# A change to a kernel

A Trainium2 kernel in Tile. Each change is traced through the code before it is run; then its result is given, and at the end why.

## The inputs

From the reference program:

~~~python
D_MODEL = 2048
BATCH = 1
SEQ = 256
DEPTH = 1
ATT_HEADS = 16
ATT_KV_HEADS = 2
HEAD_DIM = 64
ATT_WIDTH = ATT_HEADS * HEAD_DIM
KV_WIDTH = ATT_KV_HEADS * HEAD_DIM
GROUP = ATT_HEADS // ATT_KV_HEADS
WINDOW = 128
BLOCK = 128
ROT_DIM = HEAD_DIM // 4
ROPE_THETA = 500000.0
HG_HEADS = 8
HG_EXPAND = 128
HG_HEAD_V = 128
HG_F_WIDTH = HG_HEADS * HG_EXPAND
HG_V_WIDTH = HG_HEADS * HG_HEAD_V
CHUNK = 64
N_LB = DEPTH + 1
FFN_HIDDEN = ((8 * D_MODEL // 3 + 255) // 256) * 256
N_MOD = 6
IN_COLS = ATT_WIDTH + 2 * KV_WIDTH + 2 * HG_F_WIDTH + 2 * HG_V_WIDTH + 2 * D_MODEL
EPS = 1e-6
DEPTH_2 = 2
N_MIXERS = 2
GRID_W = 64
N_META = 16
NORM_EPS = 1e-6
ATTN_HEADS = 16
ATTN_KV_HEADS = 8
ATTN_GROUP = ATTN_HEADS // ATTN_KV_HEADS
ATTN_HEAD_DIM = 128
ATTN_WIDTH = ATTN_HEADS * ATTN_HEAD_DIM
ATTN_KV_WIDTH = ATTN_KV_HEADS * ATTN_HEAD_DIM
ATTN_IN = 2 * ATTN_WIDTH + 2 * ATTN_KV_WIDTH
Q_BLOCK = 128
ROPE_THETA_2 = 10000.0
ROPE_AXIS_DIM = ATTN_HEAD_DIM // 2
GLA_HEADS = 4
def setup_inputs(seed=0):
    out = dict(first_inputs(seed))
    for name, value in second_inputs(seed + 1).items():
        if name != "x":
            out[name + "_2"] = value
    return out
def setup_inputs(seed=0):
    import zlib
    import numpy as np
    out = dict(_drawn_inputs(seed))
    spreads = {}
    factors = {'hg_lower_bounds': 2.785,
     'attn_q_norm_2': 8.0,
     'attn_k_norm_2': 8.0,
     'gla_o_norm_2': 26.086,
     'post_norm_2': 2.746}
    for name, (base, spread) in spreads.items():
        noise = np.random.default_rng([zlib.crc32(name.encode()), seed]).standard_normal(out[name].shape)
        drawn = base * np.exp(spread * noise) if base else spread * noise
        out[name] = __import__('jax').numpy.asarray(drawn.astype(out[name].dtype))
    for name, factor in factors.items():
        out[name] = (out[name] * factor).astype(out[name].dtype)
    return out
~~~

## The kernel

This version passes the check below. Parts that the changes do not touch are left out, as marked.

~~~python
from contextlib import ExitStack
import concourse.bass as bass
import concourse.tile as tile
from concourse import mybir
from concourse._compat import with_exitstack
F32 = mybir.dt.float32
F32R = mybir.dt.float32r
I32 = mybir.dt.int32
U8 = mybir.dt.uint8
AF = mybir.ActivationFunctionType
ALU = mybir.AluOpType
AX = mybir.AxisListType
PSUM = bass.MemoryType.PSUM
D = 2048
S = 256
# ... lines 16 to 21 left out
KG = [2, 2, 4, 4, 4]
G1 = 28
GF = 6
# ... lines 25 to 31 stand in the diff
NRAW = 5
NHOLD = 5
NSPLIT = 3
AHEAD = 3.0
# ... lines 36 to 38 left out
HOP = dict(pe=0.2, dve=0.1, act=0.3)
# ... lines 40 to 43 left out
for _name, _w in [("c", 16), ("bada", 96), ("gpm", 16), ("gqm", 16), ("gpf", 16), ("gqf", 16),
                  ("hglb", 16), ("hgn", 1), ("pre", 32), ("post", 32), ("qn", 1), ("kn", 1),
# ... lines 46 to 51 left out
for _name, _w in [("ident", 128), ("ones", 128), ("perm1", 128), ("cos2", T2),
                  ("sin2", T2), ("invf", 1), ("esel", 15)]:
# ... lines 54 to 60 left out
def _plan(a):
# ... lines 62 to 70 left out
    for gi, gn in enumerate(FGROUPS):
# ... lines 72 to 83 left out
class Clock:
    def __init__(self):
        self.t = dict(pe=0.0, dve=0.0, act=0.0, dma=0.0)
        self.uses = {}
        self.end = 0.0
        self.table = None
# ... lines 90 to 120 stand in the diff
    def __init__(self, engine, clock, key, cost):
        self.engine, self.clock, self.key, self.cost = engine, clock, key, cost
    def __getattr__(self, name):
        f = getattr(self.engine, name)
        def issue(*args, **kw):
            aps = [(i == 0, v) for i, v in enumerate(args)] + [
# ... lines 127 to 134 left out
            if self.key == "act":
                sets = TABLES.get(kw.get("func"))
                if sets and self.clock.table not in sets:
                    self.clock.table = sets[0]
                    cost += 1.28
            self.clock.issue(self.key, cost, outs, ins)
# ... lines 141 to 144 left out
def body(ctx, tc, a, out, dbg=None):
    nc = tc.nc
    ctx.enter_context(tc.manual_schedule())
    cst = ctx.enter_context(tc.tile_pool(name="cst", bufs=1))
# ... lines 149 to 153 left out
    t1p = ctx.enter_context(tc.tile_pool(name="t1p", bufs=NT1))
    t2p = ctx.enter_context(tc.tile_pool(name="t2p", bufs=NT2))
    ps = ctx.enter_context(tc.tile_pool(name="ps", bufs=8, space=PSUM))
    rings = {}
    def taken(pool, n, tile):
        r = rings.setdefault(pool, [])
        r.append(tile.tensor.name)
        if len(r) > n:
            clock.follow(r[-1], r[-1 - n])
        return tile
    def bank(name):
        return ps.tile([128, 512], F32, tag="b", name=name)
    def slot(name, dt=F32):
# ... lines 167 to 169 left out
    def tiles(name, n, T, dt=F32):
# ... lines 171 to 180 left out
    def t1(name="t1", T=S):
        return t1p.tile([128, T2], F32, tag="t", name=name)[:, :T]
# ... lines 183 to 187 left out
    clock = Clock()
    TE = Timed(nc.tensor, clock, "pe", lambda n, kw: n / 2400.0 * (
        4.0 if "lhsT" in kw and kw["lhsT"].dtype == F32 else 1.0) + 0.0025 if n > 16 else 0.11)
    VE = Timed(nc.vector, clock, "dve", lambda n, kw: max(0.07 + n / 960.0, 0.13))
    SE = Timed(nc.scalar, clock, "act", lambda n, kw: 0.1 + n / 1200.0)
    SY = Timed(nc.sync, clock, "dma", lambda n, kw: n * 512 / 390e3)
# ... lines 194 to 196 left out
    act = SE.activation
    def dump(name, ap):
        if dbg and name in dbg:
            SY.dma_start(out=dbg[name], in_=ap)
# ... lines 201 to 206 left out
    def load_x():
        t = slot("x")
        SY.dma_start(out=t, in_=a["xt"][len(x) // 4])
        xs.append(t)
# ... lines 211 to 213 left out
    def V(name, i=0, n=1):
        o, w = _VCOLS[name]
        return vec[:, o + i:o + i + n]
    def C(name, i=0, n=None):
        o, w = _FCOLS[name]
        n = w - i if n is None else n
        return fc[:, o + i:o + i + n]
    ident = C("ident")
    ones = C("ones")
# ... lines 223 to 229 left out
    r2 = cst.tile([128, T2], F32, name="r2")
    plan = _plan(a)
    raws, splits = {}, {}
    ptr = dict(dma=0, hi=0, lo=0, use=0)
    def raw_tile(name):
        return taken("raw", NRAW, wraw.tile([128, CW], F32, tag="raw", name=name))
    def dma_chunks(upto):
        while ptr["dma"] < min(upto, len(plan)):
# ... lines 238 to 242 left out
    def split_hi(upto):
        while ptr["hi"] < min(upto, len(plan)):
            i = ptr["hi"]
# ... lines 246 to 248 left out
            SE.copy(wh[:, :n], raws[i][:, :n])
            splits[i] = [wh, None]
            ptr["hi"] += 1
    def split_lo(upto):
        while ptr["lo"] < min(upto, len(plan)):
            i = ptr["lo"]
# ... lines 255 to 260 left out
            ptr["lo"] += 1
# ... lines 262 to 272 left out
    def mm3(o, wh, wl, xh, xl, first, last, skip=False):
        kw = dict(skip_group_check=True) if skip else {}
        TE.matmul(o, lhsT=wh, rhs=xh, start=first, stop=False, **kw)
        TE.matmul(o, lhsT=wh, rhs=xl, start=False, stop=False, **kw)
        TE.matmul(o, lhsT=wl, rhs=xh, start=False, stop=last, **kw)
# ... lines 278 to 284 stand in the diff
            next(item[1])
        except StopIteration:
            bg.remove(item)
        item[2] = clock.end
    def bg_step(forced=0.0, width=14):
        t = clock.t
        end = t["pe"]
        most = max(end + AHEAD, t["dve"] + forced) if forced else end + AHEAD
        ready = lambda: t["dve"] < most and (forced or t["act"] < end + AHEADA)
        for _ in range(1 if forced else PASSES):
            for item in list(bg)[:width]:
# ... lines 296 to 305 left out
    done = set()
    def until(*keys):
        while any(k not in done for k in keys):
            yield 0.0
    held = dict(n=0, most=NHOLD)
    def acquire(n):
        while held["n"] + n > held["most"]:
# ... lines 313 to 316 left out
    def settle(cond):
        while not cond():
            bg_step(2.0)
# ... lines 320 to 326 stand in the diff
            wh, wl = next_chunk()
            for kk in range(kc):
                ks = slice(kk * 128, (kk + 1) * 128)
                k = k0 + kk
# ... lines 331 to 337 stand in the diff
        ts(out=t.bitcast(I32), in0=v.bitcast(I32), scalar1=1, scalar2=None,
           op0=ALU.arith_shift_right)
# ... lines 340 to 358 left out
    def blocks(T):
        return [(o, min(128, T - o)) for o in range(0, T, 128)]
# ... lines 361 to 368 left out
    def row_sums(st, sq, T, first, last):
        for i, (o, m) in enumerate(blocks(T)):
            TE.matmul(st[:m, i:i + 1], lhsT=sq[:, o:o + m], rhs=ones[:, 0:1],
                             start=(first and i == 0), stop=last, skip_group_check=True)
    def rstd_rows(st, T, width):
        bl = blocks(T)
        n = len(bl)
# ... lines 376 to 381 left out
        for i, (o, m) in enumerate(bl):
            ts(out=dg[:m, i, :m], in0=ident[:m, :m], scalar1=r[:m, i:i + 1], scalar2=None,
               op0=ALU.mult)
        yield 1.3
        rb = bank("rb")
        for i, (o, m) in enumerate(bl):
            TE.matmul(rb[:, o:o + m], lhsT=ones[:m, :], rhs=dg[:m, i, :m], start=True,
                             stop=True)
        return rb
    def rstd_sums(accs, T, width):
        st = bank("st")
        for i, acc in enumerate(accs):
            row_sums(st, acc, T, i == 0, i == len(accs) - 1)
        return rstd_rows(st, T, width)
    def now(gen):
        while True:
            try:
# ... lines 399 to 427 stand in the diff
            SE.copy(hi, t)
        else:
            SE.mul(hi, t, scale)
        yield 0.0
        pair_lo(hi, lo, t, scale)
        yield 0.34
    def pair_lo(hi, lo, t, scale=None):
        if scale is None:
            tt(out=lo, in0=t, in1=hi.bitcast(F32), op=ALU.subtract)
        else:
            stt(out=lo, in0=t, scalar=scale, in1=hi.bitcast(F32), op0=ALU.mult, op1=ALU.subtract)
# ... lines 439 to 442 left out
    def unit_first(j0, g):
# ... lines 444 to 446 left out
        return dict(w=g * 64, view=view, j0=j0, g=g)
    def ada_take():
        return raw_tile("araw")
    def ada_load(take=ada_take):
        if ada_todo:
# ... lines 452 to 456 left out
            ada_raw.append((u, k, raw))
    def ada_use():
        u, k, raw = ada_raw.pop(0)
        w = u["w"]
        if k == 0:
            u["bank"] = bank("ada")
        for i in range(4):
            TE.matmul(u["bank"][32 * i:32 * i + 32, :w],
                             lhsT=V("c", k).to_broadcast([128, 32]),
# ... lines 466 to 468 left out
    def ada_columns(u):
        w = u["w"]
        row = t1("row")
        SE.copy(row[:, :w], u["bank"][:, :w])
        yield 0.0
        tp = bank("adat")
        for q in range(w // 128):
            qs = slice(q * 128, (q + 1) * 128)
            TE.transpose(tp[:, qs], row[:, qs], ident)
# ... lines 478 to 481 left out
        stt(out=gcol[:, 0, j0:j0 + g], in0=modv(1, j0, g), scalar=1.0, in1=V("gpm", j0, g),
# ... lines 483 to 485 left out
    def later_load():
        if later_todo:
# ... lines 488 to 491 left out
            later_raw.append((s, j, half, raw))
    def later_use():
# ... lines 494 to 499 left out
        stt(out=m, in0=m, scalar=ada2[:, 0:1], in1=V("bada", s * KT + j), op0=ALU.add,
            op1=ALU.add)
        g = {2: (1, "gqm", 0.0), 4: (2, "gpf", 1.0), 5: (3, "gqf", 0.0)}.get(s)
        if g is not None:
            stt(out=gcol[:, g[0], j:j + 1], in0=m, scalar=g[2], in1=V(g[1], j), op0=ALU.add,
# ... lines 505 to 531 left out
    R = slice(META, T2)
# ... lines 533 to 537 left out
    def to_tokens(t, dst, key=None):
# ... lines 539 to 631 left out
    def hgrn(g):
# ... lines 633 to 641 left out
        key = slot4("key")
# ... lines 643 to 650 left out
        def own_scores():
            out_ = []
            for pr in range(2):
                sb = bank("hgs")
                for i in range(4):
                    hd, b = pr * 2 + i // 2, i % 2
                    sl = slice(b * 128, (b + 1) * 128)
                    TE.matmul(sb[:, i * 128:(i + 1) * 128], lhsT=key[:, hd, sl],
                                     rhs=q[:, hd, sl], start=True, stop=True)
                out_.append(sb)
            return out_
        def put_own(banks):
            m = uc[:, 448:576].unsqueeze(1).to_broadcast([128, 4, 128])
            for pr, sb in enumerate(banks):
                VE.copy_predicated(S8[:, pr * 4:pr * 4 + 4], m,
                                          sb.rearrange("p (a t) -> p a t", a=4))
        def scores(R, h):
            sb = bank("hgs")
# ... lines 669 to 685 left out
        for lev in range(8):
# ... lines 687 to 689 left out
            Pv, qv, kv = spl(Pg), spl(q), spl(key)
# ... lines 691 to 700 left out
            else:
                SE.copy(Rv[:, :, 0, :], kv[:, :, 0, :])
# ... lines 703 to 709 left out
            if lev:
                tt(out=Rv[:, :, 0, :], in0=Rv[:, :, 0, :], in1=kv[:, :, 0, :], op=ALU.mult)
# ... lines 712 to 715 left out
        sb = bank("hgx")
# ... lines 717 to 719 left out
        SX = key.rearrange("p a t -> p (a t)")[:, :512].rearrange("p (h t) -> p h t", h=4)
        SE.copy(SX, sb.rearrange("p (h t) -> p h t", h=4))
        yield 0.0
        o_ = Pg
        for pr in range(2):
            ob = bank("oh")
# ... lines 726 to 735 left out
            SE.mul(o_[:, pr * 2:pr * 2 + 2], ob.rearrange("p (h t) -> p h t", h=2), 0.5)
        sq = slot4("R")
        act(out=sq, in_=o_, func=AF.Square)
        dump(f"oh{g}", o_)
# ... lines 740 to 748 stand in the diff
                             start=True, stop=True)
            tt(out=o_[:, i], in0=rb[:, :S], in1=o_[:, i], op=ALU.mult)
            yield 0.34
        ohs[g] = o_
        done.add(("hgrn", g))
    ohs = {}
    def hg_gate(hd, t):
        while hd // 4 not in ohs:
# ... lines 757 to 759 left out
        yield from pair(ohh[hd], ohl[hd], t, hgn2)
    def rope1(n, t, dst):
        yield from until("angles")
        pq = bank("pq")
        TE.matmul(pq[:, :S], lhsT=C("perm1"), rhs=t, start=True, stop=True)
        u = t1()
# ... lines 766 to 768 left out
        done.add(("rope", n))
        yield 1.0
    def evac_rope1(n, p):
        t = t1()
        SE.copy(t, p)
        spawn(rope1(n, t, qr[n] if n < 8 else kr), "rope")
    def evac_av(n, p):
        t = t1()
        SE.copy(t, p)
        spawn(to_tokens(t, vat.rearrange("p (b d) -> p b d", b=2), "vat"), "rope")
    att = dict(live=0, done=0)
    def two(name, tb):
        if tb:
            return t2(name, 2, 256)
        return t1(name).rearrange("p (a t) -> p a t", a=2)
    def attend1(g, jq):
        yield from until("vat", ("rope", 8), ("rope", 2 * jq), ("rope", 2 * jq + 1))
        while att["live"] >= 2:
            yield 0.0
        att["live"] += 1
        yield from acquire(2)
        p0 = slice(64 * g, 64 * g + 64)
        sk = V("sink", g * 8 + jq * 2, 2)
        scs = []
        for tb in range(2):
            w = 128 * (tb + 1)
            sc = bank("asc")
# ... lines 796 to 802 left out
            scs.append(sc[:, :2 * w].rearrange("p (i w) -> p i w", i=2))
# ... lines 804 to 815 left out
        for tb in range(2):
# ... lines 817 to 820 left out
            pr.append(sv)
# ... lines 822 to 826 left out
        for tb in range(2):
            for i in range(2):
                SE.mul(pr[tb][:, i], pr[tb][:, i], mx[:, tb, i, 5:6])
# ... lines 830 to 865 left out
    for k in range(KT):
        sq = t1()
# ... lines 868 to 900 left out
    for gi, g in enumerate(KG):
# ... lines 902 to 905 left out
        for c in range(nch):
# ... lines 907 to 924 left out
            for i, p in enumerate(banks):
                dst, then = first_place(c * m + i * 2)
                p = p.rearrange("p (a t) -> p a t", a=2)
                if gi == 0:
                    SE.copy(dst, p)
                else:
                    tt(out=dst, in0=p, in1=dst, op=ALU.add)
                if last:
                    spawn(then, "first")
            while not last and steps < min(KT, -(-KT * (c + 1) // (nch - 2))):
# ... lines 935 to 940 left out
            if last:
                bg_step()
                if c == 8:
                    spawn(hgrn(0), "hg")
            if gi == 2:
                if c == 0:
                    later_constants()
                if c == 1:
                    spawn(angles(), "ang")
# ... lines 950 to 953 left out
    spawn(hgrn(1), "hg")
# ... lines 955 to 957 left out
    for g in range(2):
        for jq in range(4):
            spawn(attend1(g, jq), "att")
# ... lines 961 to 963 left out
    def proj(n):
        y2 = []
        for oph, opl in ((oah, oal), (ohh, ohl)):
            wh, wl = next_chunk()
            yb = bank("yp")
# ... lines 969 to 971 left out
            y2.append(yb[:, :S])
            later_chunks()
            if len(y2) == 1:
                ta = t1()
                stt(out=ta, in0=gat[2 * n], scalar=1.0, in1=y2[0], op0=ALU.add, op1=ALU.mult)
                bg_step()
            else:
                tb = t1()
                stt(out=tb, in0=gat[2 * n + 1], scalar=1.0, in1=y2[1], op0=ALU.add, op1=ALU.mult)
                tt(out=ta, in0=ta, in1=tb, op=ALU.add)
                spawn(pair(H1[0](n), H1[1](n), ta, 0.5), "pair")
                bg_step()
    for n in range(28):
        if n == 12:
            settle(lambda: 0 in ohs)
        if n == 20:
            settle(lambda: att["done"] == 8)
        win(evac_gate, n)
    for n in range(8):
        settle(lambda: len(ohs) == 2)
# ... lines 992 to 994 left out
    finish("hg", "att", "rope")
    st_["rate"] = RATES[1]
    for n in range(KT):
        proj(n)
    del x[:], xs[:]
# ... lines 1000 to 1007 stand in the diff
        yield 0.34
    def evac_y(y, accs, T, col):
        def evac(n, p):
            sq = accs[1] if n == KT - 1 else t1("sq", T)
# ... lines 1012 to 1018 stand in the diff
        t = t1("u", T)
        tt(out=t, in0=rb[:, :T], in1=y[k], op=ALU.mult)
# ... lines 1021 to 1025 left out
    def next_layer(y, yacc, Ty, ycol, Tx, xcol, G, T, evac):
        rb = now(rstd_sums(yacc, Ty, D))
        st = bank("xst")
        accs = [bank("wave") for _ in range(G)]
        t0 = T2 - Tx
        def begin(k):
# ... lines 1032 to 1034 left out
            SE.mul(hh[k][:, :Tx], x[k][:, t0:], xcol(k))
            sqs[k] = t1("sq", Tx)
            act(out=sqs[k], in_=x[k][:, t0:], func=AF.Square)
# ... lines 1038 to 1044 left out
        for k in range(KT):
            wh, wl = next_chunk()
            for g in range(G):
                ks = slice(g * 128, (g + 1) * 128)
                mm3(accs[g][:, :T], wh[:, ks], wl[:, ks], hh[k][:, :T], hl[k][:, :T], k == 0,
                    k == KT - 1)
            TE.matmul(st[:, :Tx], lhsT=ones, rhs=sqs.pop(k), start=(k == 0),
# ... lines 1052 to 1055 left out
        def norm():
            sums, spare = small("rs", 4), t1("spare")
            for i, (o, m) in enumerate(blocks(Tx)):
                stt(out=spare[:m, :m], in0=st[:m, o:o + m], scalar=1.0, in1=ident[:m, :m],
# ... lines 1060 to 1068 stand in the diff
    y, yacc = tiles("y", KT, S), [t1("yacc"), t1("yacc")]
    for n in range(KT):
        if n in (2, 5, 8, 11):
            load_x()
        run(KT, H1[0], H1[1], S, evac_y(y, yacc, S, lambda n: gcol[:, 1, n:n + 1]), n)
        if n == KT - 2:
            later_finish()
            spawn(shift_columns(), "y")
    finish("y")
# ... lines 1078 to 1080 left out
    def evac_ff(n, p):
# ... lines 1082 to 1084 left out
        t = t1("t")
        tt(out=t, in0=p[:, :S], in1=r2[:, :S], op=ALU.mult)
        spawn(ff_up(j, t, cc, zz["h"], zz["l"]) if up else ff_gate(j, t, cc), "ff")
        return 0.45
    def ff_gate(j, t, cc):
        m = t1("m")
# ... lines 1091 to 1095 left out
    def ff_up(j, t, cc, zh, zl):
        while j not in ffs:
# ... lines 1098 to 1100 left out
        yield from pair(zh[j], zl[j], t)
    H2 = (lambda k: hh[k][:, :TF]), (lambda k: hl[k][:, :TF])
    y2, yacc2 = tiles("y", KT, S), [t1("yacc"), t1("yacc")]
    def evac_part(gi):
        def evac(n, p):
            if gi == 0:
                SE.copy(y2[n], p)
            else:
                tt(out=y2[n], in0=p, in1=y2[n], op=ALU.add)
            if gi == len(FGROUPS) - 1:
                spawn(y2_sq(n), "y")
            return 0.34 * min(gi, 1)
        return evac
    def y2_sq(n):
        sq = yacc2[1] if n == KT - 1 else t1("sq")
# ... lines 1116 to 1122 stand in the diff
        if gi == 0:
            next_layer(y, yacc, S, None, S, lambda k: gcol[:, 2, k:k + 1], GF, TF, evac_ff)
            dump("x1", x[5])
# ... lines 1126 to 1130 left out
        finish("ff")
# ... lines 1132 to 1135 left out
    finish("y")
    T = T2
    tbs = blocks(T)
    HA = (lambda k: hh[k]), (lambda k: hl[k])
    kk2 = tiles("kk2", 8, T)
    vt2 = [slot(f"vt2{b}")[:, :1024].rearrange("p (h d) -> p h d", h=8) for b in range(3)]
# ... lines 1142 to 1148 stand in the diff
        return t
    def turned(t):
        u = t1("ru", T)
        for i in range(4):
            o, s = 32 * i, 32 * (i ^ 1)
            SY.dma_start(out=u[o:o + 32], in_=t[s:s + 32])
        return u
    def rope2(t, u, dst):
# ... lines 1157 to 1217 stand in the diff
        for b, (o, m) in enumerate(tbs):
            sc = bank("sc2")
            TE.matmul(sc[:m, :T], lhsT=q[:, o:o + m], rhs=kk2[j], start=True, stop=True)
            scs.append(sc)
        for b, (o, m) in enumerate(tbs):
            VE.tensor_reduce(out=mx[:m, b, 0:1], in_=scs[b][:m, :T], axis=AX.X, op=ALU.max)
        for b, (o, m) in enumerate(tbs):
# ... lines 1225 to 1228 left out
        for b, (o, m) in enumerate(tbs):
            pe = t1("pe", T)
            act(out=pe[:m], in_=scs[b][:m, :T], func=AF.Exp, scale=rq[:m, b:b + 1],
# ... lines 1232 to 1237 stand in the diff
        for b, (o, m) in enumerate(tbs):
            ts(out=pts[b][:m], in0=pts[b][:m], scalar1=mx[:m, b, 3:4], scalar2=None, op0=ALU.mult)
        yield 0.9
        pt = slot("pt")[:, :3 * T].rearrange("p (b t) -> p b t", b=3)
        for sb, (so, sn) in enumerate(tbs):
            tp = bank("tp2")
# ... lines 1244 to 1250 stand in the diff
            TE.matmul(ob[:, :T], lhsT=vt2[sb][:sn, j, :], rhs=pt[:sn, sb, :],
                             start=(sb == 0), stop=(sb == 2))
        oo[n] = oos[n]
        SE.copy(oo[n], ob[:, :T])
        if n == 3:
            dump("oo", oo[n])
# ... lines 1257 to 1298 stand in the diff
            evac_y(y, yacc, T, lambda n: V("post", n)), n)
    finish("y")
    HR = (lambda k: hh[k][:, R]), (lambda k: hl[k][:, R])
# ... lines 1302 to 1304 left out
    lr = t1("lr", T)
    gph, gpl = tiles("gph", 16, S, F32R), tiles("gpl", 16, S, F32R)
    fl = lambda t: t.rearrange("p a t -> p (a t)")
    Ns, qks, SSs, vbs, gouts = {}, {}, {}, {}, {}
    def gla_gates(hd):
        if hd:
            yield from until(("gates", hd - 1))
        N = slot("N").rearrange("p (a t) -> p a t", a=4)
        E = slot("E").rearrange("p (a t) -> p a t", a=4)
        for d in range(2):
            for i in range(2):
                zb = bank("z")
# ... lines 1317 to 1319 left out
                b = V("gkb", d * 8 + ci)
# ... lines 1321 to 1328 left out
        if hd == 0:
            dump("gN", N)
        Ns[hd] = N
        done.add(("gates", hd))
        yield 1.2
    def gla_scores(hd):
        while hd not in Ns:
            yield 0.0
        N = Ns.pop(hd)
# ... lines 1338 to 1340 left out
        SE.copy(graw, N[:, 2:4, R])
# ... lines 1342 to 1369 left out
        yield from acquire(2)
        main = bank("gm")
        bk = bank("gb")
# ... lines 1373 to 1384 left out
        for h in (64, 128):
            nb = S // (2 * h)
            halves = lambda t: t.rearrange("p a (n two h) -> p a n two h", two=2, h=h)
            v, gv, qv, kv = (halves(t) for t in (N[:, :, R], graw, q, kx[:, :, R]))
# ... lines 1389 to 1404 left out
            tt(out=Uv[:, 2:4], in0=Uv[:, 2:4], in1=kv[:, :, :, 1, :], op=ALU.mult)
            tt(out=Lv[:, 0:2], in0=Lv[:, 0:2], in1=kv[:, :, :, 0, :], op=ALU.mult)
# ... lines 1407 to 1435 left out
        SE.copy(SS[:, 0:2], main.rearrange("p (a t) -> p a t", a=2))
        yield 0.8
        mt = bank("gmt")
# ... lines 1439 to 1441 left out
        SE.copy(SS[:16, 2], mt[:16, :S])
# ... lines 1443 to 1448 left out
                                          uc[rows, 576:640], bk[rows, blk * 64:blk * 64 + 64])
        SSs[hd] = SS
# ... lines 1451 to 1457 stand in the diff
        cs = slice(n * 128, (n + 1) * 128)
        vt = bank("gv")
        TE.transpose(vt[:, 0:128], t[:, 16:144], ident)
        TE.transpose(vt[:, 128:256], t[:, 144:272], ident)
# ... lines 1462 to 1471 stand in the diff
        for n in range(4):
            ob = bank("go")
# ... lines 1474 to 1476 left out
            TE.matmul(ob[:, :S], lhsT=vM[:, cs], rhs=SS[:16, 2], start=False, stop=True)
            SE.copy(o[:, n], ob[:, :S])
# ... lines 1479 to 1485 stand in the diff
        dump(f"og{hd}", o)
        gouts[hd] = o
        yield 1.4
    def evac_lr(_, p):
        tt(out=lr, in0=p, in1=r2, op=ALU.mult)
        for hd in range(4):
            spawn(gla_gates(hd), "gates")
        return 0.35
    def evac_gqk(i, p):
        hd, n = divmod(i, 4)
# ... lines 1496 to 1500 left out
        if n < 2:
            stt(out=q[:, n], in0=p[:, p.shape[1] - S:], scalar=1.0 / 16, in1=r2[:, R],
                op0=ALU.mult, op1=ALU.mult)
        else:
            tt(out=kx[:, n - 2], in0=p, in1=r2, op=ALU.mult)
        if n == 3:
            spawn(gla_scores(hd), f"gsc{hd}")
        return 0.35
    def evac_gv(i, p):
        hd, n = divmod(i, 4)
        spawn(gla_value(hd, n, scaled("vt", p)), f"go{hd}")
        if n == 3:
            spawn(gla_out(hd), f"go{hd}")
        return 0.35
    def evac_go(n, p):
        spawn(gla_gate(n, scaled("g", p, R)), "gate")
        return 0.35
    def gla_gate(n, g):
        t = t1("gt")
# ... lines 1520 to 1523 left out
        while n // 4 not in gouts:
# ... lines 1525 to 1527 left out
        yield from pair(gph[n], gpl[n], t, gon2[:, n % 4:n % 4 + 1])
    seq3 = [(evac_lr, 0, False)]
    for hd in range(5):
# ... lines 1531 to 1535 left out
    next_layer(y, yacc, T, None, T, lambda k: V("pre", KT + k), G2, T,
               lambda i, p: seq3[i][0](seq3[i][1], p))
    dump("x3", x[5])
# ... lines 1539 to 1542 left out
    finish("gate")
    y, yacc = tiles("y", KT, S), [t1("yacc"), t1("yacc")]
    for n in range(KT):
        run(KT, lambda k: gph[k], lambda k: gpl[k], S,
            evac_y(y, yacc, S, lambda n: V("post", KT + n)), n)
    finish("y")
# ... lines 1549 to 1554 left out
    def sum_x(k):
        sums[k] = bank("sum").rearrange("p (a t) -> p a t", a=2)
        TE.matmul(sums[k], lhsT=ident, rhs=x_pair(k), start=True, stop=False)
# ... lines 1558 to 1562 left out
    for k in range(0, KT, 2):
        u = t2("u")
        tt(out=u, in0=rb, in1=y.two(k), op=ALU.mult)
        if k in sums:
            TE.matmul(sums[k], lhsT=ident, rhs=u, start=False, stop=True)
# ... lines 1568 to 1591 left out
def _layout(inp):
# ... lines 1593 to 1649 left out
    parts = dict(c=col(f["c"][0]), bada=col(f["b_ada"][0]), gpm=col(f["g_pre_mix"][0]),
# ... lines 1651 to 1653 left out
                 qn=col(f["attn_q_norm_2"][0]), kn=col(f["attn_k_norm_2"][0]),
# ... lines 1655 to 1675 left out
    esel = np.zeros((128, 15), f32)
# ... lines 1677 to 1709 left out
~~~

## The check

Each version is built for the chip and then run in the instruction-level simulator with its race detector on. The run must end, and the outputs must be finite and agree with the reference within bounds. A version can fail by a data race, a semaphore race, a deadlock, NaN or inf, wrong values, a read of memory that it has not written, or a refusal by the build. The simulator fills memory that was never written with NaN and refuses most reads of bytes that still belong to an earlier tile. Tile gives a tile its slot at its first write; tiles of one tag take their slots in the order in which the code first writes them, while other ready work may be reordered; a deadlock over slots is found when the kernel is built.

## Change 1, to the kernel above

~~~diff
--- before.py
+++ after.py
@@ -25,7 +25,6 @@
 G2 = 6
 TF = S + 2
 LAG2 = 2
-LIVE2 = 3
 NSLOT = 22
 NT1 = 14
 NT2 = 4
@@ -90,31 +89,32 @@
     @staticmethod
     def span(ap):
         dims = list(ap.ap)
-        lo = ap.offset % dims[0][0] if dims[0][0] else ap.offset
-        return ap.tensor.name, lo, lo + sum((n - 1) * s for s, n in dims[1:]) + 1
+        p, lo = divmod(ap.offset, dims[0][0] or 1 << 30)
+        return (ap.tensor.name, lo, lo + sum((n - 1) * s for s, n in dims[1:]) + 1, p,
+                p + dims[0][1])
     def issue(self, key, cost, outs, ins):
         t = self.t[key]
         spans = [(self.span(o), True) for o in outs] + [(self.span(i), False) for i in ins]
-        for (name, lo, hi), write in spans:
-            for l, h, w, k, end in self.uses.get(name, ()):
-                if l < hi and lo < h and (w or write):
+        for (name, lo, hi, p, q), write in spans:
+            for l, h, w, k, end, a, b in self.uses.get(name, ()):
+                if l < hi and lo < h and a < q and p < b and (w or write):
                     t = max(t, end + (HOP.get(k, 0.0) if k != key else 0.0))
         end = t + cost
         self.t[key] = end
         old = min(self.t["pe"], self.t["dve"], self.t["act"]) - 5.0
         if key == "dma":
             end += 2.0
-        for (name, lo, hi), write in spans:
+        for (name, lo, hi, p, q), write in spans:
             u = [e for e in self.uses.get(name, ())
                  if e[4] > old and not (e[2] == write and e[3] == key and lo <= e[0]
-                                        and e[1] <= hi)]
-            u.append((lo, hi, write, key, end))
+                                        and e[1] <= hi and p <= e[5] and e[6] <= q)]
+            u.append((lo, hi, write, key, end, p, q))
             self.uses[name] = u
         self.end = max(self.end, end)
     def follow(self, tile, before):
         ends = [e[4] for e in self.uses.pop(before, ())]
         if ends:
-            self.uses[tile] = [(0, 1 << 30, True, None, max(ends))]
+            self.uses[tile] = [(0, 1 << 30, True, None, max(ends), 0, 128)]
 TABLES = {AF.Sigmoid: ("sig",), AF.Tanh: ("sig", "exp"), AF.Exp: ("exp",), AF.Ln: ("ln",),
           AF.Sin: ("sin",)}
 class Timed:
@@ -278,7 +278,7 @@
     bg = []
     st_ = dict(quota=0.0, rate=0.0)
     def spawn(gen, name=None):
-        bg.append([name, gen, 0.0])
+        bg.append([name, gen, clock.end])
     def advance(item):
         clock.end = 0.0
         try:
@@ -320,7 +320,21 @@
     def finish(*names):
         while any(b[0] in names for b in bg):
             bg_step(2.0, 8)
+    kept = dict(n=0)
+    needs = {}
+    def keep(n):
+        kept["n"] += n
+    def space(n):
+        while kept["n"] + n > NT1 - 1:
+            yield 0.0
+        keep(n)
+    def room(evac, n):
+        return kept["n"] + (needs[evac](n) if evac in needs else 0) <= NT1 - 1
+    wave = dict(left=0, most=0)
+    done.add("r2")
     def run(nk, hi, lo, T, evac, n):
+        wave["most"] -= 1
+        settle(lambda: wave["left"] <= max(wave["most"], 0))
         acc = bank("acc")
         kc = nk if nk <= 8 else nk // 2
         for k0 in range(0, nk, kc):
@@ -331,7 +345,8 @@
                 mm3(acc[:, :T], wh[:, ks], wl[:, ks], hi(k), lo(k), k == 0, k == nk - 1)
             later_chunks()
             if k0 + kc == nk:
-                finish("norm")
+                settle(lambda: "r2" in done and room(evac, n))
+                clock.end = 0.0
                 evac(n, acc[:, :T])
             bg_step()
     def rsqrt(v, r, t):
@@ -399,29 +414,25 @@
                 next(gen)
             except StopIteration as e:
                 return e.value
-    def rstd_heads(ss, nh, T, back=True):
-        bl = blocks(T)
-        c = t1("rc", T)[:nh]
-        SE.copy(c, ss[:nh, :T])
-        yield 0.0
-        qt = bank("qt")
+    def head_sums(qt, i, nh, sq, T):
+        for b, (o, m) in enumerate(blocks(T)):
+            c = b * nh + i
+            TE.matmul(qt[:m, c:c + 1], lhsT=sq[:, o:o + m], rhs=ones[:, 0:1], start=True,
+                      stop=True)
+    def rstd_tokens(qt, nh, T):
+        n = len(blocks(T)) * nh
         v, r, w = small("hv", 24), small("hr", 24), small("hw", 24)
-        n = len(bl) * nh
         if T % 128:
             VE.memset(v[:, :n], 1.0)
-        for i, (o, m) in enumerate(bl):
-            TE.transpose(qt[:m, i * nh:(i + 1) * nh], c[:, o:o + m], ident[:nh, :nh])
         mean_eps(v, qt, T, nh, 128)
         rsqrt(v[:, :n], r[:, :n], w[:, :n])
-        yield 1.0
-        if not back:
-            return r
+        return r
+    def by_heads(r, nh, T):
         bk = bank("rbk")
-        for i, (o, m) in enumerate(bl):
+        for i, (o, m) in enumerate(blocks(T)):
             TE.transpose(bk[:nh, o:o + m], r[:m, i * nh:(i + 1) * nh], ident[:m, :m])
         c = t1("rc", T)[:nh]
         SE.copy(c, bk[:nh, :T])
-        yield 0.0
         return c
     def pair(hi, lo, t, scale=None):
         if scale is None:
@@ -740,9 +751,11 @@
         yield 0.0
         ss = bank("hgq")
         for i in range(4):
-            TE.matmul(ss[:4, :S], lhsT=C("esel", 7 - i, 4), rhs=sq[:, i], start=(i == 0),
-                             stop=(i == 3))
-        hr = yield from rstd_heads(ss, 4, S)
+            head_sums(ss, i, 4, sq[:, i], S)
+        r = rstd_tokens(ss, 4, S)
+        yield 1.0
+        hr = by_heads(r, 4, S)
+        yield 0.0
         for i in range(4):
             rb = bank("hrb")
             TE.matmul(rb[:, :S], lhsT=ident[:4, i:i + 1].to_broadcast([4, 128]), rhs=hr,
@@ -1000,8 +1013,9 @@
     dump("oah", oah[3].bitcast(F32))
     dump("ohh", ohh[3].bitcast(F32))
     dump("mgh", hh[3][:, :S].bitcast(F32))
-    def add_sq(acc, sq, n):
-        if n == 0:
+    def add_sq(acc, sq):
+        if acc.tensor.name not in done:
+            done.add(acc.tensor.name)
             VE.tensor_copy(acc, sq)
         else:
             tt(out=acc, in0=acc, in1=sq, op=ALU.add)
@@ -1012,7 +1026,7 @@
             act(out=sq, in_=p, func=AF.Square)
             SE.mul(y[n], p, col(n))
             if n < KT - 1:
-                spawn(add_sq(accs[0], sq, n), "y")
+                spawn(add_sq(accs[0], sq), "y")
         return evac
     def residual(rb, y, T, col, k):
         t0 = T2 - T
@@ -1060,9 +1074,16 @@
                     op0=ALU.mult, op1=ALU.mult, accum_out=sums[:m, i:i + 1])
             rx = yield from rstd_rows(sums, Tx, D)
             SE.copy(r2[:, :Tx], rx[:, :Tx])
+            done.add("r2")
             yield 0.0
             for g in range(G):
-                yield evac(g, accs[g][:, :T])
+                while not room(evac, g):
+                    yield 0.0
+                evac(g, accs[g][:, :T])
+                wave["left"] -= 1
+                yield 0.0
+        done.remove("r2")
+        wave.update(left=G, most=G + 1)
         spawn(norm(), "norm")
     finish("pair")
     st_["rate"] = RATES[2]
@@ -1116,7 +1137,7 @@
         act(out=sq, in_=y2[n], func=AF.Square)
         yield 0.0
         if n < KT - 1:
-            yield from add_sq(yacc2[0], sq, n)
+            yield from add_sq(yacc2[0], sq)
     for gi, gn in enumerate(FGROUPS):
         zz["h"], zz["l"] = tiles("zh", gn, S, F32R), tiles("zl", gn, S, F32R)
         n0 = 0
@@ -1142,7 +1163,6 @@
     SC2 = 128.0 ** -0.5
     ssb = {}
     oo = {}
-    oo_ = dict(live=0)
     def scaled(name, p, r=slice(0, T2)):
         t = t1(name, p.shape[1])
         tt(out=t, in0=p, in1=r2[:, r], op=ALU.mult)
@@ -1157,61 +1177,66 @@
         tt(out=u, in0=u, in1=C("sin2"), op=ALU.mult)
         tt(out=t, in0=t, in1=C("cos2"), op=ALU.mult)
         tt(out=dst, in0=t, in1=u, op=ALU.add)
-    def key_head(n, t):
+    def ready_head(p, norm):
+        t = scaled("rt", p)
         sq = t1("sq", T)
         act(out=sq, in_=t, func=AF.Square)
-        SE.mul(t, t, V("kn"))
-        u = turned(t)
+        SE.mul(t, t, norm)
+        return t, sq, turned(t)
+    def key_head(n, t, sq, u):
         yield 0.0
         if n == 0:
             yield from acquire(1)
             ssb["k"] = bank("kss")
-        TE.matmul(ssb["k"][:8, :T], lhsT=C("esel", 7 - n, 8), rhs=sq, start=(n == 0),
-                         stop=(n == 7))
+        while "k" not in ssb:
+            yield 0.0
+        head_sums(ssb["k"], n, 8, sq, T)
         rope2(t, u, kk2[n])
+        keep(-3)
+        done.add(("key", n))
         yield 1.05
         if n < 7:
             return
-        kr_ = yield from rstd_heads(ssb["k"], 8, T)
+        yield from until(*[("key", i) for i in range(8)])
+        r = rstd_tokens(ssb["k"], 8, T)
         release(1)
+        yield 1.0
+        kr_ = by_heads(r, 8, T)
+        yield 0.0
         for i in range(8):
             rb = bank("krb")
             TE.matmul(rb[:, :T], lhsT=ident[:8, i:i + 1].to_broadcast([8, 128]), rhs=kr_,
                              start=True, stop=True)
             tt(out=kk2[i], in0=rb[:, :T], in1=kk2[i], op=ALU.mult)
+            done.add(("kk2", i))
             yield 0.35
     def evac_k2(n, p):
-        t = scaled("rt", p)
-        spawn(key_head(n, t), "kv")
-        return 0.35
+        spawn(key_head(n, *ready_head(p, V("kn"))), "kv")
     def value_head(n, t):
         vt = bank("vt")
         for b, (o, m) in enumerate(tbs):
             TE.transpose(vt[:m, b * 128:(b + 1) * 128], t[:, o:o + m], ident)
         for b, (o, m) in enumerate(tbs):
             SE.copy(vt2[b][:m, n, :], vt[:m, b * 128:(b + 1) * 128])
+        keep(-1)
+        done.add(("v2", n))
         yield 0.0
     def evac_v2(n, p):
         spawn(value_head(n, scaled("rt", p)), "kv")
-        return 0.35
-    def query_head(n, t):
-        sq = t1("sq", T)
-        act(out=sq, in_=t, func=AF.Square)
-        SE.mul(t, t, V("qn"))
-        u = turned(t)
-        yield 0.0
-        ss = bank("qss")
-        TE.matmul(ss[:1, :T], lhsT=ones[:, 0:1], rhs=sq, start=True, stop=True)
+    def query_head(n, t, sq, u):
+        yield 0.0
+        qt = bank("qss")
+        head_sums(qt, 0, 1, sq, T)
         q = t1("q", T)
         rope2(t, u, q)
-        yield 1.05
-        r = yield from rstd_heads(ss, 1, T, back=False)
+        keep(-2)
+        r = rstd_tokens(qt, 1, T)
         rq = small("rq", 3)
         ts(out=rq, in0=r[:, :3], scalar1=SC2, scalar2=None, op0=ALU.mult)
+        yield 1.0
         j, i = n // 2, n % 2
-        while oo_["live"] >= 2:
-            yield 0.0
-        oo_["live"] += 1
+        yield from until(("kk2", j))
+        yield from space(3)
         yield from acquire(3)
         scs = []
         mx = small("mx2", 12).rearrange("p (b c) -> p b c", b=3)
@@ -1232,6 +1257,7 @@
                 bias=mx[:m, b, 1:2], accum_out=mx[:m, b, 2:3])
             pts.append(pe)
         release(3)
+        keep(-1)
         yield 0.0
         for b, (o, m) in enumerate(tbs):
             VE.reciprocal(out=mx[:m, b, 3:4], in_=mx[:m, b, 2:3])
@@ -1244,7 +1270,8 @@
             for b, (o, m) in enumerate(tbs):
                 TE.transpose(tp[:sn, o:o + m], pts[b][:m, so:so + sn], ident[:m, :m])
             SE.copy(pt[:sn, sb, :], tp[:sn, :T])
-        oo_["live"] -= 1
+        keep(-3)
+        yield from until(("v2", j))
         yield 0.0
         ob = bank("o2")
         for sb, (so, sn) in enumerate(tbs):
@@ -1257,42 +1284,44 @@
         yield 0.0
     oos = tiles("oo", 16, T)
     def evac_q2(n, p):
-        settle(lambda: sum(b[0] == "at" for b in bg) < LIVE2)
-        spawn(query_head(n, scaled("rt", p)), "at")
+        spawn(query_head(n, *ready_head(p, V("qn"))), "at")
         return 0.35
     oph, opl = tiles("oph", 16, T, F32R), tiles("opl", 16, T, F32R)
     def evac_g2(n, p):
-        spawn(gate_head(n, scaled("g", p)), "gate")
-        return 0.35
-    def gate_head(n, g):
+        g = scaled("g", p)
         t = t1("gt", T)
         act(out=t, in_=g, func=AF.Tanh, scale=0.5)
+        spawn(gate_head(n, g, t), "gate")
+        return 0.35
+    def gate_head(n, g, t):
         yield 0.0
         stt(out=t, in0=t, scalar=1.0, in1=g, op0=ALU.add, op1=ALU.mult)
+        keep(-1)
         yield 0.35
         while n not in oo:
             yield 0.0
         tt(out=t, in0=t, in1=oo.pop(n), op=ALU.mult)
         yield 0.35
         yield from pair(oph[n], opl[n], t, 0.5)
+        keep(-1)
     seq = [(evac_k2, n) for n in range(8)] + [(evac_v2, n) for n in range(8)]
     for j in range(8 + LAG2):
         if j < 8:
             seq += [(evac_q2, 2 * j), (evac_q2, 2 * j + 1)]
         if j >= LAG2:
             seq += [(evac_g2, 2 * (j - LAG2)), (evac_g2, 2 * (j - LAG2) + 1)]
+    need = {evac_k2: 3, evac_v2: 1, evac_q2: 3, evac_g2: 2}
     def evac_seq(i, p):
         f, n = seq[i]
+        keep(need[f])
         return f(n, p)
+    needs[evac_seq] = lambda i: need[seq[i][0]]
     next_layer(y2, yacc2, S, lambda k: gcol[:, 3, k:k + 1], T, lambda k: V("pre", k), G2, T,
                evac_seq)
     dump("x2", x[5])
     for i in range(G2, len(seq)):
-        if i == 16:
-            finish("kv")
-            dump("kk2", kk2[3])
         run(KT, HA[0], HA[1], T, evac_seq, i)
-    finish("at", "gate")
+    finish("kv", "at", "gate")
     y, yacc = tiles("y", KT, T), [t1("yacc", T), t1("yacc", T)]
     for n in range(KT):
         run(KT, lambda k: oph[k], lambda k: opl[k], T,
@@ -1451,7 +1480,7 @@
         release(2)
         yield 0.6
     def gla_value(hd, n, t):
-        if n == 0:
+        if hd not in vbs:
             vbs[hd] = (slot("vAB")[:, :1024].rearrange("p (a d) -> p a d", a=2),
                        t2("vM", 4, 128)[:16].rearrange("p a t -> p (a t)"))
         vb, vM = vbs[hd]
@@ -1462,10 +1491,12 @@
         TE.transpose(vt[:16, 256:384], t[:, 0:16], ident)
         SE.copy(vb[:, :, cs], vt[:, :256].rearrange("p (a d) -> p a d", a=2))
         SE.copy(vM[:, cs], vt[:16, 256:384])
+        done.add(("value", hd, n))
         yield 0.0
     def gla_out(hd):
         while hd not in SSs:
             yield 0.0
+        yield from until(*[("value", hd, n) for n in range(4)])
         SS, (vv, vM) = SSs.pop(hd), vbs.pop(hd)
         o = slot4("og")
         acc = t1("oacc")
@@ -1479,7 +1510,7 @@
             sq = t1("osq")
             act(out=sq, in_=ob[:, :S], func=AF.Square)
             yield 0.0
-            yield from add_sq(acc, sq, n)
+            yield from add_sq(acc, sq)
         rb = yield from rstd_sums([acc], S, 512)
         for n in range(4):
             tt(out=o[:, n], in0=rb[:, :S], in1=o[:, n], op=ALU.mult)
~~~

### Trace

**Step 1. Hunks in order.**
- `LIVE2` is removed.
- `Clock.span`, `issue` and `follow` gain partition ranges. This is a build-time estimate only.
- `spawn` starts an item at `clock.end`.
- New names: `kept`, `needs`, `keep`, `space`, `room`, `wave`, and `"r2"` in `done`. `run` waits on `wave` and `room` instead of `finish("norm")`.
- `rstd_heads` becomes `head_sums`, `rstd_tokens` and `by_heads`. Sums go straight into PSUM columns, with no `rc` copy and no `qt` transpose.
- `hgrn` uses these, with bank `hgq`.
- `add_sq` keys its first write on `acc.tensor.name`.
- `norm` evacuates wave banks under `room`.
- Key, value, query and gate heads count tag `t` tiles; `oo_` and the `finish("kv")` at i == 16 go.
- `gla_value` and `gla_out` become order-independent.

**Step 2. Clock.** The entry tuple grows from five to seven. `issue` unpacks seven, `follow` writes seven, and `e[4]` is still the end. `divmod(ap.offset, dims[0][0] or 1 << 30)` gives the same `lo` as before. A wrong estimate could only reorder emission; Tile still tracks the accesses. Lines 296-305, the inside of `bg_step`, are left out.

**Step 3. `head_sums` shapes and written bits.** For keys T = 272, so blocks are 128, 128, 16 and nh = 8. Head 0 writes columns 0, 8, 16; head 3 writes 3, 11, 19; head 7 writes 7, 15, 23. Each is `lhsT=sq[:, o:o + m]` [128, m] against `ones[:, 0:1]`, giving [m, 1]. Contraction covers all 128 partitions of a head, so the result is the old sum, already turned.

Does each `start=True` erase earlier columns of `kss`? The Trainium skill's PSUM page says first_mm clears bits over the bank's quadrants, not data. No column accumulates a second matmul, so nothing is lost. `rstd_tokens` reads the layout `i * nh` per block that the old transposes produced. The third block fills 16 partitions only, and `if T % 128: VE.memset(v[:, :n], 1.0)` covers the others, as before. For `hgrn`, nh = 4 and T = 256: columns 0 to 7, all in one step.

**Step 4. Back to rows.** `by_heads` transposes `r[:m, i * nh:(i + 1) * nh]` into `bk[:nh, o:o + m]` and copies to `c`. The operands are those of the removed tail. The first write of `r` is in `rsqrt`, before the yield.

**Step 5. Key heads out of order.** `run` can evacuate k6 as soon as r2 is done, before `norm` reaches k0. Does k6 touch a missing `ssb["k"]`? `while "k" not in ssb` holds it until head 0 acquires. Head 7 waits `until(*[("key", i) for i in range(8)])`, so all 24 columns and eight rope results exist before `rstd_tokens`. Queries wait for `("kk2", j)`, added after the in-place scaling is emitted, and for `("v2", j)` before reading `vt2`. These replace the removed `finish("kv")`.

**Step 6. PSUM banks, eight.** The wave holds 6, plus `xst` and the old `rb`: 8. At the first `run`, `most` goes 7 to 6 and left = 6 passes; `acc` takes the old `rb`'s place because `residual` has finished with it. `norm` reads `st` to the end, then allocates a new `rb`: 6 + acc + rb = 8. After the copy into `r2` that bank frees. At k0, left = 5, acc and `kss` make 7, with one for transients. The second run needs left <= 5, the third <= 4, the eighth 0. Queries hold 3 under `acquire`, against a cap of 5, so with acc and one transient that is at most 7. It fits.

**Step 7. Tag `t`, 14 slots.** Key: `rt`, `sq`, `ru` = 3, returned by `keep(-3)` after their last read. Query: 3; `q` is created when `sq` has been read by `head_sums`, so still 3. Then -2, +3 for `pe`, -1 after the scores consumed `q`, -3 after the transposes: net 0. Value: 1, -1. Gate: 2, -1 once `g` is read, -1 after `pair`. The cap is 13; the uncounted `rc` of the key normalisation makes 14, exactly the pool. `spare` and `sqs` are dead by the first evacuation, and the next `yacc` is first written after `finish`.

**Step 8. Can the counters lock?** `space(3)` needs kept <= 10. A lock needs 11 idle `q` and gate tiles with no query past `space`. Keys and values only return tiles. Queries are spawned ahead of their gates (LAG2 = 2), and a ready front query takes its three whenever kept <= 10. A run is about 48 matmuls of 272 columns, some 5.5 us, and a backlog of 11 looks remote. It is not excluded by a printed line.

**Step 9. Other pools.** More queries than three may now hold `rq` from `small`. That pool's depth is in left-out lines. `pt` lives from the transposes to `o2`, and score work is serialised by `acquire(3)`, so few overlap.

**Step 10. `add_sq` names.** If two `yacc` tiles shared a name, the second layer's first sum would read unwritten bytes. `taken` and `follow` in the clock match tiles by `tensor.name` across reuses of one `name`, which makes sense only if names are distinct. The naming code itself is not printed.

**Step 11. GLA and r2.** Run 1 may evacuate a later value before n = 0: `if hd not in vbs` allocates, and `gla_out` waits for four `("value", hd, n)`. `gla_scores` still follows n == 3, though lines 1531-1535 are left out. `done.remove("r2")` follows an earlier add each time, and `run` waits for the new add, so `scaled` never reads an old `r2`.

**Step 12. Weighing.** No certain fault was found. The riskiest new access is k6 or k7 reaching `kss` early, closed by `while "k" not in ssb` and the `until` over eight keys. Residual risks, in order: a slot lock through `small` or the counters, then the tile-name key. The forecast is a pass.

Verdict before the run: it passes the check (chance of passing: 75 in 100).

### Result

The version passed the check.

## Why change 1 passed

A near version deadlocked:

~~~text
DeadlockException: Deadlock detected!
Tile ru_18985 (needed by I-18986, InstDMACopy from kernel.py::141) is waiting for a slot of tag 't' of pool 't1p' (bufs=14); all of that tag's slots are held by rt_18867, rt_18877, rt_18893, rt_18909, rt_18980, ru_18872, ru_18882, ru_18898, ru_18914, sq_18869, sq_18879, sq_18895, sq_18911, sq_18982.
If the tiles on a line above must be live at the same time, raise bufs= for their tag or give some of them another tag.
  line 1702, in kernel: with _tile.TileContext(nc) as tc:
~~~

From that version to this one (the hunks that bear on the fault; 21 others are left out):

~~~diff
--- before.py
+++ after.py
@@ -321,5 +321,19 @@
         while any(b[0] in names for b in bg):
             bg_step(2.0, 8)
+    kept = dict(n=0)
+    needs = {}
+    def keep(n):
+        kept["n"] += n
+    def space(n):
+        while kept["n"] + n > NT1 - 1:
+            yield 0.0
+        keep(n)
+    def room(evac, n):
+        return kept["n"] + (needs[evac](n) if evac in needs else 0) <= NT1 - 1
+    wave = dict(left=0, most=0)
+    done.add("r2")
     def run(nk, hi, lo, T, evac, n):
+        wave["most"] -= 1
+        settle(lambda: wave["left"] <= max(wave["most"], 0))
         acc = bank("acc")
         kc = nk if nk <= 8 else nk // 2
@@ -332,5 +346,6 @@
             later_chunks()
             if k0 + kc == nk:
-                finish("norm")
+                settle(lambda: "r2" in done and room(evac, n))
+                clock.end = 0.0
                 evac(n, acc[:, :T])
             bg_step()
@@ -1059,7 +1075,14 @@
             rx = yield from rstd_rows(sums, Tx, D)
             SE.copy(r2[:, :Tx], rx[:, :Tx])
+            done.add("r2")
             yield 0.0
             for g in range(G):
-                yield evac(g, accs[g][:, :T])
+                while not room(evac, g):
+                    yield 0.0
+                evac(g, accs[g][:, :T])
+                wave["left"] -= 1
+                yield 0.0
+        done.remove("r2")
+        wave.update(left=G, most=G + 1)
         spawn(norm(), "norm")
     finish("pair")
@@ -1167,9 +1189,14 @@
             yield from acquire(1)
             ssb["k"] = bank("kss")
+        while "k" not in ssb:
+            yield 0.0
         head_sums(ssb["k"], n, 8, sq, T)
         rope2(t, u, kk2[n])
+        keep(-3)
+        done.add(("key", n))
         yield 1.05
         if n < 7:
             return
+        yield from until(*[("key", i) for i in range(8)])
         r = rstd_tokens(ssb["k"], 8, T)
         release(1)
@@ -1278,16 +1311,16 @@
         if j >= LAG2:
             seq += [(evac_g2, 2 * (j - LAG2)), (evac_g2, 2 * (j - LAG2) + 1)]
+    need = {evac_k2: 3, evac_v2: 1, evac_q2: 3, evac_g2: 2}
     def evac_seq(i, p):
         f, n = seq[i]
+        keep(need[f])
         return f(n, p)
+    needs[evac_seq] = lambda i: need[seq[i][0]]
     next_layer(y2, yacc2, S, lambda k: gcol[:, 3, k:k + 1], T, lambda k: V("pre", k), G2, T,
                evac_seq)
     dump("x2", x[5])
     for i in range(G2, len(seq)):
-        if i == 16:
-            finish("kv")
-            dump("kk2", kk2[3])
         run(KT, HA[0], HA[1], T, evac_seq, i)
-    finish("at", "gate")
+    finish("kv", "at", "gate")
     y, yacc = tiles("y", KT, T), [t1("yacc", T), t1("yacc", T)]
     for n in range(KT):
~~~

The place most likely to break was tag `t` of pool `t1p`, 14 slots. `ready_head` writes three tiles per head (`rt`, `sq`, `ru`), which live until `head_sums` and `rope2` are issued in a background generator.

The near version charged nothing for them: `norm` did `yield evac(g, accs[g][:, :T])` and `run` did `finish("norm")`. Its message lists five `rt`, five `sq` and four `ru`, so 14 held, while `ru_18985` waits. Four whole heads use 12 slots, and the fifth gets two and lacks one. Likely these are key heads, the first that the wave evacuates; neither the message nor the printed hunks say.

Here `evac_seq` does `keep(need[f])` with 3 per key. After four heads 12 + 3 exceeds `NT1 - 1` = 13, so `while not room(evac, g)` in `norm`, and `room(evac, n)` in `run`, hold the fifth back until `keep(-3)` follows `rope2`. Only a released count lets the next head write.

The rule follows from the check's statement of first-write order and from the message: code that writes a further tile of a full tag before it issues the holders' last readers cannot be scheduled when all those readers stand behind that write, by engine order (which `manual_schedule` fixes here) or by dependency.

On a chip. No chip run of this version is shown, and a pass in the simulator leaves that open.

The trace in hindsight. The forecast was right. Step 7 decided it: a cap of 13 plus one uncounted `rc` gives 14. It did not run the wave itself, where 12 + 3 = 15 > 13 refuses the fifth head. Step 12 ranked `kss` as the riskiest access, while the near run broke on tag `t`.

Step 8's lock is real arithmetic (11 + 3 = 14 > 13), but its "remote" was a timing guess; the pass shows that the build did not meet it. The suffixed names in the message, such as `rt_18867`, support step 10. Step 9's depth of `small` and step 11's `seq3` rested on left-out lines; the pass settles them for this build.

To carry over. When evacuations are let run ahead of the background work that frees their tiles, count the tiles each one writes against the tag's slots, and find the test made before the first write together with the decrement that follows the last reader.
